# A change to a kernel

A Trainium2 kernel in raw Bass. Each change is traced through the code before it is run; then its result is given, and at the end why.

## The inputs

From the reference program:

~~~python
D_MODEL = 1024
BATCH = 1
SEQ = 256
DEPTH = 1
A_HEADS = 8
A_HEAD_DIM = 64
A_WIDTH = A_HEADS * A_HEAD_DIM
MOBA_BLOCK = 256
MOBA_TOPK = 3
MOBA_QCHUNK = 128
M_HEADS = 4
M_HEAD_DIM = 128
M_WIDTH = M_HEADS * M_HEAD_DIM
M_CONV = 4
M_CHUNK = 64
N_EXPERTS = 32
TOP_K = 4
D_FF = 1024
SWIGLU_LIMIT = 7.0
SWIGLU_ALPHA = 1.702
MOE_BLOCK = 256
ROPE_THETA = 10000.0
EPS = 1e-6
NEG = -1e30
IN_SIZES = (A_WIDTH, A_WIDTH, A_WIDTH, M_WIDTH, M_WIDTH, M_WIDTH, M_WIDTH, M_HEADS, M_HEADS, D_MODEL, D_MODEL)
IN_SPLITS = tuple(sum(IN_SIZES[:i + 1]) for i in range(len(IN_SIZES) - 1))
IN_COLS = sum(IN_SIZES)
kernel_name = 'hybrid_moba_mlstm_moe_block'
_drawn_inputs = setup_inputs
def setup_inputs(seed: int = 0) -> dict:
    key = jax.random.key(seed)
    ks = jax.random.split(key, 18)
    f32 = jnp.float32
    L = DEPTH
    def nrm(k, shape, scale):
        return jax.random.normal(k, shape, f32) * scale
    return {
        'x': nrm(ks[0], (BATCH, SEQ, D_MODEL), 1.0),
        'norm_mix_w': 1.0 + nrm(ks[1], (L, D_MODEL), 0.02),
        'w_in': nrm(ks[2], (L, D_MODEL, IN_COLS), D_MODEL ** -0.5),
        'm_conv_w': nrm(ks[3], (L, M_CONV, 2 * M_WIDTH), M_CONV ** -0.5),
        'm_conv_b': nrm(ks[4], (L, 2 * M_WIDTH), 0.01),
        'm_gate_bias': jnp.concatenate([nrm(ks[5], (L, M_HEADS), 0.1),
                                        3.0 + 3.0 * jax.random.uniform(ks[6], (L, M_HEADS), f32)], axis=-1),
        'm_head_norm_w': 1.0 + nrm(ks[7], (L, M_WIDTH), 0.02),
        'w_branch': nrm(ks[8], (L, A_WIDTH + M_WIDTH, D_MODEL), A_WIDTH ** -0.5),
        'w_out': nrm(ks[9], (L, D_MODEL, D_MODEL), D_MODEL ** -0.5),
        'norm_ffn_w': 1.0 + nrm(ks[10], (L, D_MODEL), 0.02),
        'w_router': nrm(ks[11], (L, D_MODEL, N_EXPERTS), D_MODEL ** -0.5),
        'b_router': nrm(ks[12], (L, N_EXPERTS), 0.01),
        'w_mlp1': nrm(ks[13], (L, N_EXPERTS, D_MODEL, 2 * D_FF), D_MODEL ** -0.5),
        'b_mlp1': nrm(ks[14], (L, N_EXPERTS, 2 * D_FF), 0.01),
        'w_mlp2': nrm(ks[15], (L, N_EXPERTS, D_FF, D_MODEL), D_FF ** -0.5),
        'b_mlp2': nrm(ks[16], (L, N_EXPERTS, D_MODEL), 0.01),
        'norm_final_w': 1.0 + nrm(ks[17], (D_MODEL,), 0.02),
    }
def setup_inputs(seed=0):
    import zlib
    import numpy as np
    out = dict(_drawn_inputs(seed))
    spreads = {}
    factors = {'m_conv_b': 3.531,
     'm_head_norm_w': 2.82,
     'b_mlp1': 8.0,
     'b_mlp2': 8.0,
     'norm_final_w': 2.869}
    for name, (base, spread) in spreads.items():
        noise = np.random.default_rng([zlib.crc32(name.encode()), seed]).standard_normal(out[name].shape)
        drawn = base * np.exp(spread * noise) if base else spread * noise
        out[name] = __import__('jax').numpy.asarray(drawn.astype(out[name].dtype))
    for name, factor in factors.items():
        out[name] = (out[name] * factor).astype(out[name].dtype)
    return out
~~~

## The kernel

This version passes the check below. Parts that the changes do not touch are left out, as marked.

~~~python
from contextlib import ExitStack
import numpy as np
import concourse.bass as bass
from concourse import mybir
F32 = mybir.dt.float32
I32 = mybir.dt.int32
ALU = mybir.AluOpType
ACT = mybir.ActivationFunctionType
AX = mybir.AxisListType.X
P = 128
S = 256
TT = S // P
D = 1024
KB = D // P
AH, ADH = 8, 64
MH, MDH = 4, 128
AW = AH * ADH
MW = MH * MDH
CONV = 4
E = 32
TOPK = 4
FF = 1024
C = 64
NR = S // C
LIMIT = 7.0
ALPHA = 1.702
EPS = 1e-6
NEG = -1e30
N = 512
O_MI = 3 * AW + 4 * MW
O_G = O_MI + 2 * MH
SLICES = ["mq", "mk", "mv", "aq", "ak", "av", "mo", "ga0", "ga1", "gm0", "gm1"]
COL = {"aq": 0, "ak": AW, "av": 2 * AW, "mq": 3 * AW, "mk": 3 * AW + MW, "mv": 3 * AW + 2 * MW,
       "mo": 3 * AW + 3 * MW, "ga0": O_G, "ga1": O_G + N, "gm0": O_G + 2 * N, "gm1": O_G + 3 * N}
SLOT = 2 * FF
RING = 12
Q_BRANCH = 2 * len(SLICES)
Q_OUT = Q_BRANCH + 4
Q_MOE = Q_OUT + 4
ITEMS = E + S * TOPK // C
PER_EXPERT = 12
assert RING == PER_EXPERT
K_ID, K_COS, K_SIN = 0, 128, 256
K_MASK, K_MASKT, K_LOWER, K_ONES = 320, 448, 576, 704
K_IOTA, K_SEL, K_END = 832, 1088, 1600
def constants():
    c = np.zeros((P, K_END), np.float32)
    p = np.arange(P)
    c[:, K_ID:K_ID + P] = np.eye(P)
    inv = np.float32(10000.0) ** (-np.arange(0, ADH, 2, dtype=np.float32) / np.float32(ADH))
    for t in range(TT):
        ang = (p + P * t).astype(np.float32)[:, None] * inv[None, :].astype(np.float32)
        c[:, K_COS + ADH * t:K_COS + ADH * (t + 1)] = np.tile(np.cos(ang), 2)
# ... lines 54 to 57 left out
    c[:, K_ONES:K_ONES + P] = 1.0
    c[:, K_IOTA:K_IOTA + S] = np.arange(S)
    for h in range(MH):
        c[h, K_SEL + P * h:K_SEL + P * (h + 1)] = 1.0
    return c
def slot_of(q):
    return q % RING
def build(nc, x, norm_mix_w, w_in, m_conv_w, m_conv_b, m_gate_bias, m_head_norm_w, w_branch, w_out,
          norm_ffn_w, w_router, b_router, w_mlp1, b_mlp1, w_mlp2, b_mlp2, norm_final_w, table, out):
    with ExitStack() as ctx:
        def sb(name, shape, dt=F32):
            return ctx.enter_context(nc.sbuf_tensor(name, shape, dt))
        def sem(name):
            return ctx.enter_context(nc.semaphore(name))
        ring = sb("ring", [P, RING, SLOT])
        cst = sb("cst", [P, K_END])
        xs = sb("xs", [P, TT, D])
        xn = sb("xn", [P, TT, D])
        xnT = sb("xnT", [P, KB, S])
        rows = sb("rows", [60, P])
        cols = sb("cols", [P, 60])
        gbias = sb("gbias", [MH, 2])
        wgate = sb("wgate", [P, KB, 2 * MH])
        wr = sb("wr", [P, KB, E])
        brt = sb("brt", [P, E])
        st = sb("st", [P, 16])
# ... lines 84 to 93 left out
        sgm = sb("sgm", [P, TT, D])
# ... lines 95 to 101 left out
        sg = sga[:, :, :].rearrange("p t (a s) -> p (t a) s", s=S)
        dg = smo[:, :, :].rearrange("p t (a s) -> p (t a) s", s=P)
        ps = wm[:, :, :, :].rearrange("p h b s -> p h (b s)")
        pt = mqk[:, :, :].rearrange("p a s -> p (a s)")[:, 0:4 * 3 * P].rearrange("p (a s) -> p a s", a=4)
        wffn = smo[:, :, :].rearrange("p t n -> p (t n)")
        wfin = av[:, :, :].rearrange("p t n -> p (t n)")
        lgT = rt[:, 0, 0:S]
        b1row = pre[0:1, :, :].rearrange("p a s -> p (a s)")[:, 0:2 * FF]
        yaT = pre[:, 0:4, 0:S]
        ymT = pre[:, 4:8, 0:S]
        mg = qk[:, :, :, :].rearrange("p a t n -> p (a t n)").rearrange("p (t n) -> p t n", t=TT)
        mgT = xnT
        lg = sb("lg", [P, TT, 6, E])
# ... lines 115 to 133 left out
        gatedT = smo[:, 0, 0:S]
        B = [ctx.enter_context(nc.psum_tensor(f"bank{i}", [P, N], F32)) for i in range(8)]
        s_wffn = sem("norm_ffn_w_in")
        s_x, s_cst, s_small, s_small2 = sem("x_in"), sem("constants_in"), sem("small_in"), sem("late_small_in")
        landed = [sem(f"slot{i}_landed") for i in range(RING)]
        slots_used = sem("slots_used")
        sumsq, meansq, root, rstd = sem("sumsq"), sem("meansq"), sem("root"), sem("rstd")
        xn_ready = sem("xn_ready")
        rows_turned, cols_ready = sem("rows_turned"), sem("cols_ready")
        xT_turned, xT_even, xT_odd = sem("xT_turned"), sem("xT_even"), sem("xT_odd")
        gates_done, grow, gexp = sem("gates_done"), sem("gate_rows"), sem("gate_exp")
        pads = sem("pads")
        taken = {n: sem(f"taken_{n}") for n in SLICES}
# ... lines 147 to 176 left out
        out_sem = sem("out_stored")
        ident = cst[:, K_ID:K_ID + P]
        ones = cst[:, K_ONES:K_ONES + P]
        def wcol(i):
            return cols[:, i:i + 1]
        NORM_MIX, NORM_FFN, CONV_W, CONV_B, HEAD_W = 0, 8, 16, 48, 56
        def slab(q, n):
            return ring[:, slot_of(q):slot_of(q) + n, :]
        def loads_before(q):
            return sum(1 for p in range(slot_of(q), q, RING) if p >= Q_BRANCH or p % 2 == 0)
        def wslice(n):
            return slab(2 * n, 2).rearrange("p a (k n) -> p (a k) n", n=N)
        def wblock(q0, b):
            return ring[:, slot_of(q0 + b // 2), (b % 2) * D:(b % 2 + 1) * D]
        w_in2, w_branch2, w_out2 = w_in[0], w_branch[0], w_out[0]
        block = ctx.enter_context(nc.Block())
        @block.sync
        def _(sp):
            sp.dma_start(xs[:, :, :], x[0].rearrange("(t p) d -> p t d", p=P)).then_inc(s_x, 16)
            sp.dma_start(cst[:, :], table[:, :]).then_inc(s_cst, 16)
            for n, name in enumerate(SLICES):
                if n == 1:
                    sp.wait_ge(s_small, 16 * 8)
                if 2 * n >= RING:
                    sp.wait_ge(slots_used, 2 * n + 2 - RING)
                src = w_in2[:, COL[name]:COL[name] + N].rearrange("(k p) n -> p k n", p=P)
                sp.dma_start(wslice(n), src).then_inc(landed[slot_of(2 * n)], 16)
            for q0, w in ((Q_BRANCH, w_branch2), (Q_OUT, w_out2)):
                for j in range(4):
                    sp.wait_ge(slots_used, q0 + j + 1 - RING)
                    dst = ring[:, slot_of(q0 + j), :].rearrange("p (b n) -> p b n", b=2)
                    src = w[2 * P * j:2 * P * (j + 1), :].rearrange("(b p) n -> p b n", p=P)
                    sp.dma_start(dst, src).then_inc(landed[slot_of(q0 + j)], 16)
            def expert(e, freed):
                for k in range(KB):
                    sp.wait_ge(slots_used, freed(k))
                    sp.dma_start(ring[:, slot_of(Q_MOE + k), :], w_mlp1[0, e, k * P:(k + 1) * P, :])\
                      .then_inc(landed[slot_of(Q_MOE + k)], 16)
                for j in range(4):
                    k = KB + j
                    sp.wait_ge(slots_used, freed(k))
                    dst = ring[:, slot_of(Q_MOE + k), :].rearrange("p (h n) -> p h n", h=2)
                    src = w_mlp2[0, e].rearrange("(h j p) n -> j p h n", h=2, j=4)[j]
                    sp.dma_start(dst, src).then_inc(landed[slot_of(Q_MOE + k)], 16)
            expert(0, lambda k: Q_MOE + k + 1 - RING)
            sp.wait_ge(tabled, 1)
            with sp.Fori(1, E) as e:
                before = sp.value_load(first_item[0:1, bass.ds(e, 1)], min_val=1, max_val=ITEMS - 1)
                expert(e, lambda k: before * PER_EXPERT + (Q_MOE - PER_EXPERT + k + 1))
            sp.wait_ge(out_sem, 16 * TT)
        @block.gpsimd
        def _(pool):
            pool.memset(pre[:, :, 0:3], 0.0).then_inc(pads, 1)
            pool.memset(vaug[:, :, :, MDH:MDH + 1], 1.0).then_inc(pads, 1)
            pool.wait_ge(merged, 2 * TT)
            pool.memset(yw, 0.0).then_inc(yw_zero, 1)
            pool.wait_ge(yw_zero, 1)
            for g in range(2):
                pool.dma_start(yw[g * C:g * C + E, :], b_mlp2[0, :, g * N:(g + 1) * N]).then_inc(b2_in, 16)
            pool.wait_ge(slots_used, Q_OUT)
            pool.dma_start(b1row, b_mlp1[0, 0:1, :]).then_inc(b1_in, 16)
            pool.wait_ge(tabled, 1)
            with pool.Fori(1, E) as e:
                before = pool.value_load(first_item[0:1, bass.ds(e, 1)], min_val=1, max_val=ITEMS - 1)
                pool.wait_ge(b1_free, before)
                pool.dma_start(b1row, b_mlp1[0, bass.ds(e, 1), :]).then_inc(b1_in, 16)
        @block.scalar
        def _(act):
# ... lines 245 to 256 left out
            def preload(func):
                nc.scalar.activation(warm[:, :], cst[0:1, K_ONES:K_ONES + 1], func).then_inc(warmed, 1)
            def norm_root(i):
                for t in range(TT):
                    if i:
                        act.wait_ge(resid, 2 * TT * (i - 1) + 2 * (t + 1))
                    nc.scalar.activation(xn[:, t, :], xs[:, t, :], ACT.Square, accum_out=st[:, t:t + 1])\
                      .then_inc(sumsq, 1)
                    act.wait_ge(meansq, TT * i + t + 1)
                    nc.scalar.activation(st[:, 4 + t:5 + t], st[:, 2 + t:3 + t], ACT.Sqrt).then_inc(root, 1)
            def take(name, outs, func=ACT.Copy):
                n = SLICES.index(name)
                act.wait_ge(slots_used, 2 * n + 2)
                for j in range(2):
                    src = B[2 * (n % 2) + j][:, :]
                    dst = outs(j)
                    if len(dst.shape) == 3:
                        src = src.rearrange("p (a b) -> p a b", a=dst.shape[1])
                    nc.scalar.activation(dst, src, func).then_inc(taken[name], 1)
            act.wait_ge(s_x, 16)
            norm_root(0)
            act.wait_ge(cols_ready, 1)
            for k in (2, 3, 6, 7):
                act.wait_ge(xT_turned, k // 2 + 1)
                nc.scalar.activation(xnT[:, k, :], B[4 + k // 2][:, (k % 2) * S:(k % 2 + 1) * S], ACT.Copy,
                                     scale=wcol(NORM_MIX + k)).then_inc(xT_odd, 1)
            act.wait_ge(grow, 3)
            nc.scalar.activation(gr[:, 3, :], gr[:, 2, :], ACT.Exp, scale=-1.0).then_inc(gexp, 1)
            act.wait_ge(grow, 4)
            nc.scalar.activation(gr[:, 3, :], gr[:, 3, :], ACT.Ln).then_inc(gexp, 1)
            act.wait_ge(pads, 2)
            take("mq", lambda j: pre[:, 2 * j:2 * j + 2, 3:3 + S])
            take("mk", lambda j: pre[:, MH + 2 * j:MH + 2 * j + 2, 3:3 + S])
            for g in range(2):
                act.wait_ge(conv, MH * CONV * (g + 1))
                nc.scalar.activation(sg[:, MH * g:MH * (g + 1), :], mqk[:, MH * g:MH * (g + 1), :], ACT.Sigmoid)\
                  .then_inc(silu_sig, 1)
            take("mv", lambda j: vaug[:, j, :, 0:MDH])
            act.wait_ge(gcols, 1)
            nc.scalar.activation(gcol[:, 1, :, :], B[6][:, 8:16].rearrange("p (t h) -> p t h", t=TT), ACT.Exp)\
              .then_inc(gcols_act, 1)
            act.wait_ge(diag, 1)
            for h in range(MH):
                off = B[4 + h // 2][:, (h % 2) * S + P:(h % 2) * S + 2 * P]
                for b, (src, s0) in enumerate(((dg[:, 2 * h, :], 0), (off, 0), (dg[:, 2 * h + 1, :], 1))):
                    nc.scalar.activation(wm[:, h, b, :], src, ACT.Exp, bias=gcol[:, 0, s0, h:h + 1]).then_inc(wexp, 1)
            take("av", lambda j: av[:, j, :])
            take("mo", lambda j: smo[:, j, :], ACT.Sigmoid)
            act.wait_ge(hnorm, 3)
            nc.scalar.activation(hs[:, 2, :, :], hs[:, 1, :, :], ACT.Sqrt).then_inc(hroot, 1)
            def softmax(h):
                act.wait_ge(nsmax, h + 1)
                if h >= 4:
                    act.wait_ge(p_turned, h - 3)
                for t in range(TT):
                    lo, hi = (0, P) if t == 0 else (P, 3 * P)
                    nc.scalar.activation(ps[:, h % 4, lo:hi], B[4 + h % 4][:, lo:hi], ACT.Exp,
                                         bias=am[:, h, 1, t:t + 1], scale=ADH ** -0.5,
                                         accum_out=am[:, h, 2, t:t + 1]).then_inc(probs, 1)
            for h in range(4):
                softmax(h)
            take("ga0", lambda j: sga[:, j, 0:N], ACT.Sigmoid)
            take("ga1", lambda j: sga[:, j, N:D], ACT.Sigmoid)
            for h in range(4, AH):
                softmax(h)
            take("gm0", lambda j: sgm[:, j, 0:N], ACT.Sigmoid)
            take("gm1", lambda j: sgm[:, j, N:D], ACT.Sigmoid)
            act.wait_ge(ym, 3)
            act.dma_start(wffn, norm_ffn_w[0:1, :].broadcast_to([P, D])).then_inc(s_wffn, 16)
            act.wait_ge(apv, 4)
            act.dma_start(wfin, norm_final_w.rearrange("(a d) -> a d", a=1).broadcast_to([P, D]))\
               .then_inc(s_small2, 16)
# ... lines 329 to 336 left out
            for t in range(TT):
                act.wait_ge(xT_turned, 4 + 2 * t + 2)
                nc.scalar.activation(xnT[:, 4:8, t * P:(t + 1) * P],
                                     B[5 + 2 * t][:, :].rearrange("p (k s) -> p k s", k=4), ACT.Copy).then_inc(xT_odd, 1)
            preload(ACT.Exp)
            act.wait_ge(neg_top, 1)
            for t in range(TT):
                nc.scalar.activation(lg[:, t, 2, :], lg[:, t, 0, :], ACT.Exp, bias=mx8[:, t, 8:9]).then_inc(rexp, 1)
            def take_xg(ready):
                act.wait_ge(gath, ready)
                nc.scalar.activation(xg, B[6][:, :], ACT.Copy).then_inc(xg_out, 1)
            take_xg(1)
            items = act.value_load(first_item[0:1, E:E + 1], min_val=1, max_val=ITEMS - 1)
            with act.Fori(0, items) as i:
                act.wait_ge(glu_ready, i + 1)
                nc.scalar.activation(sig, glu, ACT.Sigmoid, scale=ALPHA).then_inc(sig_ready, 1)
                take_xg(i + 2)
                act.wait_ge(turned_b, i + 1)
                nc.scalar.activation(actT[:, 2:4, :], B[4][:, 0:2 * P].rearrange("p (j c) -> p j c", j=2), ACT.Copy)\
                  .then_inc(actT_b, 1)
                act.wait_ge(slots_used, i * PER_EXPERT + (Q_MOE + PER_EXPERT))
                nc.scalar.activation(yw, B[7][:, :], ACT.Copy).then_inc(yw_ready, 1)
            preload(ACT.Sqrt)
            norm_root(2)
# ... lines 361 to 364 left out
        def _(pe):
            mm = nc.tensor.matmul
            def turn():
                pe.wait_ge(xn_ready, TT)
                for k in range(KB):
                    for t in range(TT):
                        last = nc.tensor.transpose(B[4 + k // 2][:, (k % 2) * S + t * P:(k % 2) * S + (t + 1) * P],
                                                   xn[:, t, k * P:(k + 1) * P], ident)
                    if k % 2:
                        last.then_inc(xT_turned, 1)
            def turn_tile(t):
                pe.wait_ge(xn_ready, TT + t + 1)
                for k in range(KB):
                    last = nc.tensor.transpose(B[4 + 2 * t + k // 4][:, (k % 4) * P:(k % 4 + 1) * P],
                                               xn[:, t, k * P:(k + 1) * P], ident)
                    if k % 4 == 3:
                        last.then_inc(xT_turned, 1)
            def project(n):
                name = SLICES[n]
                w = wslice(n)
                pe.wait_ge(landed[slot_of(2 * n)], 16 * (loads_before(2 * n) + 1))
                if n >= 2:
                    pe.wait_ge(taken[SLICES[n - 2]], 2)
                for j in range(2):
                    bank = B[2 * (n % 2) + j]
                    if n < 2:
                        for f in range(2):
                            for k in range(KB):
                                last = mm(bank[:, f * S:(f + 1) * S], w[:, k, (2 * j + f) * P:(2 * j + f + 1) * P],
                                          xnT[:, k, :], start=(k == 0), stop=(k == KB - 1))
                    else:
                        for k in range(KB):
                            last = mm(bank[:, :], xnT[:, k, j * P:(j + 1) * P], w[:, k, :],
                                      start=(k == 0), stop=(k == KB - 1))
                last.then_inc(slots_used, 2)
            pe.wait_ge(s_cst, 16)
            pe.wait_ge(s_small, 16 * 8)
            nc.tensor.transpose(B[0][:, 0:60], rows[:, :], ident[0:60, 0:60]).then_inc(rows_turned, 1)
            turn()
            pe.wait_ge(cols_ready, 1)
            pe.wait_ge(xT_even, 4)
            pe.wait_ge(xT_odd, 4)
            project(0)
            for g in range(2):
                for k in range(KB):
                    last = mm(B[4 + g][0:MH, 0:S], wgate[:, k, g * MH:(g + 1) * MH], xnT[:, k, :],
                              start=(k == 0), stop=(k == KB - 1))
                last.then_inc(gates_done, 1)
            project(1)
            pe.wait_ge(grow, 10)
            for h in range(MH):
                mm(B[4 + h // 2][:, (h % 2) * S:(h % 2 + 1) * S], cst[0:MH, K_SEL + P * h:K_SEL + P * (h + 1)],
                   gr[:, 6, :], start=True, stop=True).then_inc(mbc, 1)
            for g, row in enumerate((5, 7)):
                for t in range(TT):
# ... lines 420 to 434 left out
            for h in range(MH):
# ... lines 436 to 438 left out
                mm(o[:, S:S + MDH + 1], wm[:, h, 1, :], vaug[:, 0, h, :], start=True, stop=False)
                mm(o[:, S:S + MDH + 1], wm[:, h, 2, :], vaug[:, 1, h, :], start=False, stop=True).then_inc(mpv, 1)
            project(5)
            project(6)
# ... lines 443 to 450 left out
            def scores(h):
                o, r = B[4 + h % 4], (h % 2) * ADH
                if h >= 4:
                    pe.wait_ge(yaT_ready, 2)
                    pe.wait_ge(pT_ready, 4)
                q, k = qkT[r:r + ADH, h // 2, :], qkT[r:r + ADH, 4 + h // 2, :]
                mm(o[:, 0:P], q[:, 0:P], k[:, 0:P], start=True, stop=True)
                mm(o[:, P:3 * P], q[:, P:S], k[:, :], start=True, stop=True).then_inc(scored, 1)
            def turn_probs(h):
                pe.wait_ge(pnorm, 2 * h + 2)
                for b in range(3):
                    last = nc.tensor.transpose(B[4 + h % 4][:, b * P:(b + 1) * P], ps[:, h % 4, b * P:(b + 1) * P], ident)
                last.then_inc(p_turned, 1)
            def attend(h):
                pe.wait_ge(pT_ready, h + 1)
                o = B[4 + (h - h % 2) % 4][(h % 2) * ADH:(h % 2 + 1) * ADH, :]
                v = av[:, :, h * ADH:(h + 1) * ADH]
                p = pt[:, h % 4, :]
                mm(o[:, 0:P], v[:, 0, :], p[:, 0:P], start=True, stop=True)
                mm(o[:, P:S], v[:, 0, :], p[:, P:2 * P], start=True, stop=False)
                last = mm(o[:, P:S], v[:, 1, :], p[:, 2 * P:3 * P], start=False, stop=True)
                if h % 2:
                    last.then_inc(apv, 1)
# ... lines 474 to 505 left out
            for j in range(4):
                pe.wait_ge(landed[slot_of(Q_BRANCH + j)], 16 * (loads_before(Q_BRANCH + j) + 1))
            for c in range(2 * TT):
                t, n = c // 2, c % 2
                if c < 2:
                    pe.wait_ge(taken[SLICES[9 + c]], 2)
                    pe.wait_ge(yaT_ready, 4)
                else:
# ... lines 514 to 522 left out
                else:
                    last.then_inc(slots_used, 4)
            for t in range(TT):
                for k in range(KB):
# ... lines 527 to 533 left out
            for j in range(4):
                pe.wait_ge(landed[slot_of(Q_OUT + j)], 16 * (loads_before(Q_OUT + j) + 1))
            for c in range(2 * TT):
                t, n = c // 2, c % 2
# ... lines 538 to 546 left out
                else:
                    last.then_inc(slots_used, 4)
            turn_tile(1)
            pe.wait_ge(s_small2, 16 * 2)
            pe.wait_ge(xT_even, 6)
            pe.wait_ge(xT_odd, 6)
            for a in range(2):
                for j in range(4):
# ... lines 555 to 564 left out
            mm(B[4][0:1, 0:E], ones[:, 0:1], sel[0], start=True, stop=False)
            mm(B[4][0:1, 0:E], ones[:, 0:1], sel[1], start=False, stop=True).then_inc(counted, 1)
            mm(B[6][:, 0:E], lower, sel[0], start=True, stop=True)
            mm(B[6][:, E:2 * E], lower, sel[1], start=True, stop=False)
            mm(B[6][:, E:2 * E], ones, sel[0], start=False, stop=True).then_inc(ranked, 1)
            def gather(ready):
                pe.wait_ge(onehot, ready)
                for t in range(TT):
                    for g in range(2):
                        last = mm(B[6][g * C:(g + 1) * C, :], oneh[:, t, :], xn[:, t, g * N:(g + 1) * N],
                                  start=(t == 0), stop=(t == TT - 1), skip_group_check=True)
                last.then_inc(gath, 1)
            def turn_gates(ready):
                pe.wait_ge(gated_ready, ready)
                for t in range(TT):
                    last = nc.tensor.transpose(B[5][:, t * P:(t + 1) * P], gated[:, t, :], ident)
                last.then_inc(gt_turned, 1)
            def turn_rows(ready):
                pe.wait_ge(xg_out, ready)
                for j in range(4):
                    last = nc.tensor.transpose(B[6][:, j * P:(j + 1) * P], xg[:, j * P:(j + 1) * P], ident)
                last.then_inc(xg_turned, 1)
            def scatter():
                for t in range(TT):
                    for g in range(2):
                        for c in range(2):
                            o = c * C
                            last = mm(B[2 * t + g][o:o + C, :], gatedT[g * C:(g + 1) * C, t * P + o:t * P + o + C],
                                      yw[g * C:(g + 1) * C, :], start=False, stop=False, skip_group_check=True)
                last.then_inc(scat, 1)
# ... lines 595 to 603 left out
            with pe.Fori(0, items) as i:
# ... lines 605 to 614 left out
                for k in range(KB):
                    q = slot_of(Q_MOE + k)
                    if k == 1:
                        pe.wait_ge(yw_ready, i + 1)
                    pe.wait_ge(landed[q], e * 16 + 16 * (loads_before(Q_MOE + k) + 1))
                    for u in range(2):
                        for g in range(2):
                            last = mm(B[4 + u][g * C:(g + 1) * C, :], xgT[:, k % 4, k // 4, :],
                                      ring[:, q, u * FF + g * N:u * FF + (g + 1) * N],
                                      start=False, stop=(k == KB - 1), skip_group_check=True)
                    last.then_inc(slots_used, 1)
                scatter()
                gather(2 * i + 4)
# ... lines 628 to 634 left out
                for j in range(4):
# ... lines 636 to 641 left out
                    q = slot_of(Q_MOE + KB + j)
                    pe.wait_ge(landed[q], e * 16 + 16 * (loads_before(Q_MOE + KB + j) + 1))
                    for h in range(2):
                        for g in range(2):
                            last = mm(B[7][g * C:(g + 1) * C, :], actT[:, j, h * C:(h + 1) * C],
                                      ring[:, q, h * D + g * N:h * D + (g + 1) * N],
                                      start=(j == 0 and h == 0), stop=(j == 3 and h == 1), skip_group_check=True)
                    last.then_inc(slots_used, 1)
            pe.wait_ge(gT_ready, items + 1)
            pe.wait_ge(yw_ready, items + 1)
# ... lines 652 to 655 left out
        def _(dve):
            v = nc.vector
            def norm(i, t):
                n = TT * i + t + 1
                dve.wait_ge(sumsq, n)
                v.tensor_scalar(st[:, 2 + t:3 + t], st[:, t:t + 1], 1.0 / D, EPS, ALU.mult, ALU.add).then_inc(meansq, 1)
                dve.wait_ge(root, n)
                v.reciprocal(st[:, 6 + t:7 + t], st[:, 4 + t:5 + t]).then_inc(rstd, 1)
                dve.wait_ge(rstd, n)
            dve.wait_ge(s_x, 16)
            for t in range(TT):
                norm(0, t)
                v.tensor_scalar(xn[:, t, :], xs[:, t, :], st[:, 6 + t:7 + t], None, ALU.mult).then_inc(xn_ready, 1)
            dve.wait_ge(rows_turned, 1)
            v.tensor_copy(cols[:, :], B[0][:, 0:60]).then_inc(cols_ready, 1)
            dve.wait_ge(cols_ready, 1)
            for k in (0, 1, 4, 5):
                dve.wait_ge(xT_turned, k // 2 + 1)
                v.tensor_scalar(xnT[:, k, :], B[4 + k // 2][:, (k % 2) * S:(k % 2 + 1) * S], wcol(NORM_MIX + k),
                                None, ALU.mult).then_inc(xT_even, 1)
            dve.wait_ge(gates_done, 2)
            for g in range(2):
                v.tensor_scalar(gr[:, g, :], B[4 + g][0:MH, 0:S], gbias[:, g:g + 1], None, ALU.add).then_inc(grow, 1)
            dve.wait_ge(grow, 2)
            v.scalar_tensor_tensor(out=gr[:, 2, :], in0=gr[:, 1, :], scalar=-1.0, in1=gr[:, 1, :],
                                   op0=ALU.mult, op1=ALU.max).then_inc(grow, 1)
            dve.wait_ge(gexp, 1)
            v.tensor_scalar(gr[:, 3, :], gr[:, 3, :], 1.0, None, ALU.add).then_inc(grow, 1)
            dve.wait_ge(gexp, 2)
            v.scalar_tensor_tensor(out=gr[:, 4, :], in0=gr[:, 1, :], scalar=0.0, in1=gr[:, 3, :],
                                   op0=ALU.min, op1=ALU.subtract).then_inc(grow, 1)
            dve.wait_ge(grow, 5)
            v.tensor_tensor_scan(gr[:, 2, :], gr[:, 4, :], gr[:, 4, :], 0.0, ALU.add, ALU.bypass).then_inc(grow, 1)
            dve.wait_ge(grow, 6)
            v.tensor_tensor(gr[:, 5, :], gr[:, 0, :], gr[:, 2, :], ALU.subtract).then_inc(grow, 1)
            dve.wait_ge(grow, 7)
            v.tensor_tensor_scan(gr[:, 4, :], gr[:, 5, :], gr[:, 5, :], 0.0, ALU.max, ALU.bypass).then_inc(grow, 1)
            dve.wait_ge(grow, 8)
            v.tensor_scalar(gr[:, 6, :], gr[:, 4, :], -1.0, None, ALU.mult).then_inc(grow, 1)
            v.scalar_tensor_tensor(out=gr[:, 7, :], in0=gr[:, 2, :], scalar=-1.0, in1=gr[:, 4, :],
                                   op0=ALU.mult, op1=ALU.subtract).then_inc(grow, 1)
            def convolve(g):
                dve.wait_ge(taken["mk" if g else "mq"], 2)
                for j in range(CONV - 1, -1, -1):
                    for b in range(MH * g, MH * (g + 1)):
                        w = wcol(CONV_W + 2 * MH * j + b)
                        if j == CONV - 1:
                            v.tensor_scalar(mqk[:, b, :], pre[:, b, j:j + S], w, wcol(CONV_B + b), ALU.mult, ALU.add)\
                             .then_inc(conv, 1)
                        else:
                            dve.wait_ge(conv, MH * CONV * g + MH * (CONV - 2 - j) + (b - MH * g) + 1)
                            v.scalar_tensor_tensor(out=mqk[:, b, :], in0=pre[:, b, j:j + S], scalar=w,
                                                   in1=mqk[:, b, :], op0=ALU.mult, op1=ALU.add).then_inc(conv, 1)
            def silu_mul(g):
                dve.wait_ge(silu_sig, g + 1)
                for b in range(MH * g, MH * (g + 1)):
                    v.scalar_tensor_tensor(out=mqk[:, b, :], in0=mqk[:, b, :], scalar=MDH ** -0.5 if g else 1.0,
                                           in1=sg[:, b, :], op0=ALU.mult, op1=ALU.mult).then_inc(silu, 1)
            def rotate(g):
                name = "ak" if g else "aq"
                n = SLICES.index(name)
                dve.wait_ge(slots_used, 2 * n + 2)
                for t in range(TT):
                    src = B[2 * (n % 2) + t][:, :].rearrange("p (h d) -> p h d", h=AH)
# ... lines 720 to 723 left out
                    o = qk[:, g, t, :].rearrange("p (h d) -> p h d", h=AH)
                    v.tensor_tensor(a, src, cos, ALU.mult).then_inc(rope_step, 1)
                    v.tensor_tensor(b[:, :, 32:64], src[:, :, 0:32], sin, ALU.mult).then_inc(rope_step, 1)
                    v.tensor_tensor(b[:, :, 0:32], src[:, :, 32:64], sin, ALU.mult).then_inc(taken[name], 1)
                    dve.wait_ge(rope_step, 4 * (TT * g + t) + 2)
                    dve.wait_ge(taken[name], t + 1)
                    v.tensor_tensor(o[:, :, 0:32], a[:, :, 0:32], b[:, :, 0:32], ALU.subtract).then_inc(rope_step, 1)
                    v.tensor_tensor(o[:, :, 32:64], a[:, :, 32:64], b[:, :, 32:64], ALU.add).then_inc(rope_step, 1)
                    dve.wait_ge(rope_step, 4 * (TT * g + t) + 4)
# ... lines 733 to 756 left out
            for h in range(MH):
                dve.wait_ge(mpv, h + 1)
                o = B[4 + h][:, :].rearrange("p (t n) -> p t n", t=TT)
                den = o[:, :, MDH]
                v.tensor_scalar(dn[:, h, 2, :], den, -1.0, None, ALU.mult).then_inc(mden, 1)
                dve.wait_ge(mden, 4 * h + 1)
                v.tensor_tensor(dn[:, h, 0, :], den, dn[:, h, 2, :], ALU.max).then_inc(mden, 1)
# ... lines 764 to 794 left out
            def head_max(h):
                dve.wait_ge(scored, h + 1)
                o = B[4 + h % 4]
                for t in range(TT):
                    d = o[:, 2 * P * t:2 * P * t + P]
                    v.tensor_tensor(d, d, mask, ALU.add).then_inc(masked, 1)
                dve.wait_ge(masked, 2 * h + 2)
                for t in range(TT):
                    lo, hi = (0, P) if t == 0 else (P, 3 * P)
                    v.tensor_reduce(am[:, h, 0, t:t + 1], o[:, lo:hi], AX, ALU.max).then_inc(smax, 1)
                dve.wait_ge(smax, 2 * h + 2)
                v.tensor_scalar(am[:, h, 1, :], am[:, h, 0, :], -ADH ** -0.5, None, ALU.mult).then_inc(nsmax, 1)
            def head_norm(h):
                dve.wait_ge(probs, 2 * h + 2)
                v.reciprocal(am[:, h, 3, :], am[:, h, 2, :]).then_inc(psum_r, 1)
                dve.wait_ge(psum_r, h + 1)
                for t in range(TT):
                    lo, hi = (0, P) if t == 0 else (P, 3 * P)
                    v.tensor_scalar(ps[:, h % 4, lo:hi], ps[:, h % 4, lo:hi], am[:, h, 3, t:t + 1], None, ALU.mult)\
                     .then_inc(pnorm, 1)
            def take_pT(h):
                dve.wait_ge(p_turned, h + 1)
                if h >= 4:
                    dve.wait_ge(apv, 2)
                v.tensor_copy(pt[:, h % 4, :], B[4 + h % 4][:, 0:3 * P]).then_inc(pT_ready, 1)
            def take_yaT(j):
                dve.wait_ge(apv, j + 1)
                v.tensor_copy(yaT[:, j, :], B[4 + 2 * (j % 2)][:, 0:S]).then_inc(yaT_ready, 1)
# ... lines 823 to 831 left out
            for b in range(MH):
                dve.wait_ge(ym_turned, b // 2 + 1)
                v.tensor_scalar(ymT[:, b, :], B[4 + b // 2 * 2 + 1][:, (b % 2) * S:(b % 2 + 1) * S], wcol(HEAD_W + b),
                                None, ALU.mult).then_inc(ymT_ready, 1)
            dve.wait_ge(taken["gm1"], 2)
            for c in range(2 * TT):
# ... lines 838 to 840 left out
                else:
                    dve.wait_ge(slots_used, Q_OUT)
                cut = slice(n * N, (n + 1) * N)
                v.tensor_tensor(sga[:, t, cut], B[2 - 2 * (c % 2)][:, :], sga[:, t, cut], ALU.mult).then_inc(gated_br, 1)
                v.tensor_tensor(sgm[:, t, cut], B[2 - 2 * (c % 2) + 1][:, :], sgm[:, t, cut], ALU.mult).then_inc(gated_br, 1)
                dve.wait_ge(gated_br, 2 * c + 2)
                v.tensor_tensor(mg[:, t, cut], sga[:, t, cut], sgm[:, t, cut], ALU.add).then_inc(merged, 1)
            for t in range(TT):
                for n in range(2):
# ... lines 850 to 853 left out
                    else:
                        dve.wait_ge(slots_used, Q_MOE)
                    v.tensor_tensor(xs[:, t, cut], B[c][:, :], xs[:, t, cut], ALU.add).then_inc(resid, 1)
                norm(1, t)
# ... lines 858 to 861 left out
                v.tensor_copy(xnT[:, 0:4, t * P:(t + 1) * P], B[4 + 2 * t][:, :].rearrange("p (k s) -> p k s", k=4))\
                 .then_inc(xT_even, 1)
            for c in range(2 * TT):
                v.memset(B[c][:, :], 0.0).then_inc(opened, 1)
# ... lines 866 to 880 left out
            v.memset(mx8[:, :, TOPK:8], 3.0e38).then_inc(router_step, 1)
            v.tensor_scalar(mx8[:, :, 8:9], mx8[:, :, 0:1], -1.0, None, ALU.mult).then_inc(neg_top, 1)
            dve.wait_ge(router_step, 4)
            for t in range(TT):
# ... lines 885 to 910 left out
            def place(e, i):
                after = dve.value_load(first_item[0:1, bass.ds(e + 1, 1)], min_val=1, max_val=ITEMS)
                r = nc.s_assert_within(after - 1 - i, 0, NR - 1, skip_runtime_bounds_check_because=
                                       "an expert has 1 to NR tiles, by the sum that made the table")
                return cst[:, bass.ds(r * C + K_IOTA, C)], [pos[:, t, bass.ds(e, 1)] for t in range(TT)]
            def one_hots(e, i):
                places, at = place(e, i)
                for t in range(TT):
                    v.tensor_scalar(oneh[:, t, :], places, at[t], None, ALU.is_equal).then_inc(onehot, 1)
            def take_xgT(ready):
                dve.wait_ge(xg_turned, ready)
                v.tensor_copy(xgT, B[6][:, :].rearrange("p (j g s) -> p j g s", j=4, g=2)).then_inc(xg_ready, 1)
# ... lines 923 to 988 left out
_INS = ["x", "norm_mix_w", "w_in", "m_conv_w", "m_conv_b", "m_gate_bias", "m_head_norm_w", "w_branch", "w_out",
        "norm_ffn_w", "w_router", "b_router", "w_mlp1", "b_mlp1", "w_mlp2", "b_mlp2", "norm_final_w"]
def kernel(**inputs):
# ... lines 992 to 995 left out
    for name in _INS:
        a = np.ascontiguousarray(inputs[name])
        arrays[f"in_{name}_dram"] = a
        args.append(nc.dram_tensor(f"in_{name}_dram", a.shape, mybir.dt.from_np(a.dtype), kind="ExternalInput").ap())
    table = constants()
    arrays["table_dram"] = table
    args.append(nc.dram_tensor("table_dram", table.shape, F32, kind="ExternalInput").ap())
    args.append(nc.dram_tensor("out_dram", (1, S, D), F32, kind="ExternalOutput").ap())
# ... lines 1004 to 1007 left out
~~~

## The check

Each version is built for the chip and then run in the instruction-level simulator with its race detector on. The run must end, and the outputs must be finite and agree with the reference within bounds. A version can fail by a data race, a semaphore race, a deadlock, NaN or inf, wrong values, a read of memory that it has not written, or a refusal by the build. The simulator fills memory that was never written with NaN and refuses most reads of bytes that still belong to an earlier tile.

## Change 1, to the kernel above

~~~diff
--- before.py
+++ after.py
@@ -3,6 +3,7 @@
 import concourse.bass as bass
 from concourse import mybir
 F32 = mybir.dt.float32
+F32R = mybir.dt.float32r
 I32 = mybir.dt.int32
 ALU = mybir.AluOpType
 ACT = mybir.ActivationFunctionType
@@ -34,12 +35,17 @@
        "mo": 3 * AW + 3 * MW, "ga0": O_G, "ga1": O_G + N, "gm0": O_G + 2 * N, "gm1": O_G + 3 * N}
 SLOT = 2 * FF
 RING = 12
+HALF = SLOT // N
 Q_BRANCH = 2 * len(SLICES)
 Q_OUT = Q_BRANCH + 4
 Q_MOE = Q_OUT + 4
 ITEMS = E + S * TOPK // C
 PER_EXPERT = 12
 assert RING == PER_EXPERT
+MIX_RING = 7
+SLOTS = [q % MIX_RING for q in range(Q_MOE - 1)] + [MIX_RING]
+SLOTS += list(range(MIX_RING + 1, RING)) + SLOTS[Q_BRANCH:Q_MOE]
+assert sorted(SLOTS[Q_MOE:]) == list(range(RING))
 K_ID, K_COS, K_SIN = 0, 128, 256
 K_MASK, K_MASKT, K_LOWER, K_ONES = 320, 448, 576, 704
 K_IOTA, K_SEL, K_END = 832, 1088, 1600
@@ -61,7 +67,7 @@
         c[h, K_SEL + P * h:K_SEL + P * (h + 1)] = 1.0
     return c
 def slot_of(q):
-    return q % RING
+    return SLOTS[q]
 def build(nc, x, norm_mix_w, w_in, m_conv_w, m_conv_b, m_gate_bias, m_head_norm_w, w_branch, w_out,
           norm_ffn_w, w_router, b_router, w_mlp1, b_mlp1, w_mlp2, b_mlp2, norm_final_w, table, out):
     with ExitStack() as ctx:
@@ -69,11 +75,17 @@
             return ctx.enter_context(nc.sbuf_tensor(name, shape, dt))
         def sem(name):
             return ctx.enter_context(nc.semaphore(name))
+        base = -(-nc.sbuf_base // 32) * 32
         ring = sb("ring", [P, RING, SLOT])
         cst = sb("cst", [P, K_END])
         xs = sb("xs", [P, TT, D])
         xn = sb("xn", [P, TT, D])
+        xhi_at = -(-nc.sbuf_base // 32) * 32
         xnT = sb("xnT", [P, KB, S])
+        xhi = nc.alloc_sbuf_tensor_at("xhi", [P, KB, S], F32R, offset=xhi_at)
+        xlo = nc.alloc_sbuf_tensor_at("xlo", [P, KB, S], F32R, offset=base + 4 * SLOT * MIX_RING)
+        whi = nc.alloc_sbuf_tensor_at("whi", [P, 2, HALF, N], F32R, offset=base + 4 * SLOT * (MIX_RING + 1))
+        wlo = nc.alloc_sbuf_tensor_at("wlo", [P, 2, HALF, N], F32R, offset=base + 4 * SLOT * (MIX_RING + 3))
         rows = sb("rows", [60, P])
         cols = sb("cols", [P, 60])
         gbias = sb("gbias", [MH, 2])
@@ -105,6 +117,7 @@
         pt = mqk[:, :, :].rearrange("p a s -> p (a s)")[:, 0:4 * 3 * P].rearrange("p (a s) -> p a s", a=4)
         wffn = smo[:, :, :].rearrange("p t n -> p (t n)")
         wfin = av[:, :, :].rearrange("p t n -> p (t n)")
+        xT32 = sgm[:, :, :].rearrange("p a (b s) -> p (a b) s", s=S)
         lgT = rt[:, 0, 0:S]
         b1row = pre[0:1, :, :].rearrange("p a s -> p (a s)")[:, 0:2 * FF]
         yaT = pre[:, 0:4, 0:S]
@@ -137,6 +150,8 @@
         s_x, s_cst, s_small, s_small2 = sem("x_in"), sem("constants_in"), sem("small_in"), sem("late_small_in")
         landed = [sem(f"slot{i}_landed") for i in range(RING)]
         slots_used = sem("slots_used")
+        hi_ready, hi_used, lo_ready = sem("w_hi_ready"), sem("w_hi_used"), sem("w_lo_ready")
+        xh_even, xh_odd, xl_even, xl_odd = sem("x_hi_even"), sem("x_hi_odd"), sem("x_lo_even"), sem("x_lo_odd")
         sumsq, meansq, root, rstd = sem("sumsq"), sem("meansq"), sem("root"), sem("rstd")
         xn_ready = sem("xn_ready")
         rows_turned, cols_ready = sem("rows_turned"), sem("cols_ready")
@@ -180,12 +195,10 @@
         def wcol(i):
             return cols[:, i:i + 1]
         NORM_MIX, NORM_FFN, CONV_W, CONV_B, HEAD_W = 0, 8, 16, 48, 56
-        def slab(q, n):
-            return ring[:, slot_of(q):slot_of(q) + n, :]
         def loads_before(q):
-            return sum(1 for p in range(slot_of(q), q, RING) if p >= Q_BRANCH or p % 2 == 0)
-        def wslice(n):
-            return slab(2 * n, 2).rearrange("p a (k n) -> p (a k) n", n=N)
+            return SLOTS[:q].count(SLOTS[q])
+        def raw(u):
+            return ring[:, slot_of(u), :].rearrange("p (k n) -> p k n", n=N)
         def wblock(q0, b):
             return ring[:, slot_of(q0 + b // 2), (b % 2) * D:(b % 2 + 1) * D]
         w_in2, w_branch2, w_out2 = w_in[0], w_branch[0], w_out[0]
@@ -194,16 +207,20 @@
         def _(sp):
             sp.dma_start(xs[:, :, :], x[0].rearrange("(t p) d -> p t d", p=P)).then_inc(s_x, 16)
             sp.dma_start(cst[:, :], table[:, :]).then_inc(s_cst, 16)
-            for n, name in enumerate(SLICES):
-                if n == 1:
+            for u in range(Q_BRANCH):
+                if u == 2:
                     sp.wait_ge(s_small, 16 * 8)
-                if 2 * n >= RING:
-                    sp.wait_ge(slots_used, 2 * n + 2 - RING)
-                src = w_in2[:, COL[name]:COL[name] + N].rearrange("(k p) n -> p k n", p=P)
-                sp.dma_start(wslice(n), src).then_inc(landed[slot_of(2 * n)], 16)
+                if u >= MIX_RING:
+                    sp.wait_ge(lo_ready, u - MIX_RING + 1)
+                c, k0 = COL[SLICES[u // 2]], (u % 2) * HALF * P
+                src = w_in2[k0:k0 + HALF * P, c:c + N].rearrange("(k p) n -> p k n", p=P)
+                sp.dma_start(raw(u), src).then_inc(landed[slot_of(u)], 16)
             for q0, w in ((Q_BRANCH, w_branch2), (Q_OUT, w_out2)):
                 for j in range(4):
-                    sp.wait_ge(slots_used, q0 + j + 1 - RING)
+                    if slot_of(q0 + j) == MIX_RING:
+                        sp.wait_ge(slots_used, Q_BRANCH)
+                    else:
+                        sp.wait_ge(lo_ready, q0 + j - MIX_RING + 1)
                     dst = ring[:, slot_of(q0 + j), :].rearrange("p (b n) -> p b n", b=2)
                     src = w[2 * P * j:2 * P * (j + 1), :].rearrange("(b p) n -> p b n", p=P)
                     sp.dma_start(dst, src).then_inc(landed[slot_of(q0 + j)], 16)
@@ -218,7 +235,7 @@
                     dst = ring[:, slot_of(Q_MOE + k), :].rearrange("p (h n) -> p h n", h=2)
                     src = w_mlp2[0, e].rearrange("(h j p) n -> j p h n", h=2, j=4)[j]
                     sp.dma_start(dst, src).then_inc(landed[slot_of(Q_MOE + k)], 16)
-            expert(0, lambda k: Q_MOE + k + 1 - RING)
+            expert(0, lambda k: (Q_BRANCH, Q_OUT, Q_MOE)[k // 4])
             sp.wait_ge(tabled, 1)
             with sp.Fori(1, E) as e:
                 before = sp.value_load(first_item[0:1, bass.ds(e, 1)], min_val=1, max_val=ITEMS - 1)
@@ -228,6 +245,18 @@
         def _(pool):
             pool.memset(pre[:, :, 0:3], 0.0).then_inc(pads, 1)
             pool.memset(vaug[:, :, :, MDH:MDH + 1], 1.0).then_inc(pads, 1)
+            for b in range(2):
+                k = slice(4 * b + 2, 4 * b + 4)
+                pool.wait_ge(xh_odd, 2 * b + 2)
+                pool.wait_ge(xT_odd, 2 * b + 2)
+                nc.gpsimd.tensor_tensor(xlo[:, k, :], xT32[:, k, :], xhi[:, k, :].bitcast(F32), ALU.subtract)\
+                  .then_inc(xl_odd, 1)
+            for u in range(Q_BRANCH):
+                pool.wait_ge(hi_ready, u + 1)
+                if u >= 2:
+                    pool.wait_ge(slots_used, u - 1)
+                nc.gpsimd.tensor_tensor(wlo[:, u % 2], raw(u), whi[:, u % 2].bitcast(F32), ALU.subtract)\
+                  .then_inc(lo_ready, 1)
             pool.wait_ge(merged, 2 * TT)
             pool.memset(yw, 0.0).then_inc(yw_zero, 1)
             pool.wait_ge(yw_zero, 1)
@@ -273,24 +302,37 @@
                     if len(dst.shape) == 3:
                         src = src.rearrange("p (a b) -> p a b", a=dst.shape[1])
                     nc.scalar.activation(dst, src, func).then_inc(taken[name], 1)
+            def split(*units):
+                for u in units:
+                    act.wait_ge(landed[slot_of(u)], 16 * (loads_before(u) + 1))
+                    if u >= 2:
+                        act.wait_ge(hi_used, u - 1)
+                    nc.scalar.activation(whi[:, u % 2], raw(u), ACT.Copy).then_inc(hi_ready, 1)
             act.wait_ge(s_x, 16)
             norm_root(0)
+            split(0)
             act.wait_ge(cols_ready, 1)
             for k in (2, 3, 6, 7):
                 act.wait_ge(xT_turned, k // 2 + 1)
-                nc.scalar.activation(xnT[:, k, :], B[4 + k // 2][:, (k % 2) * S:(k % 2 + 1) * S], ACT.Copy,
-                                     scale=wcol(NORM_MIX + k)).then_inc(xT_odd, 1)
+                src = B[4 + k // 2][:, (k % 2) * S:(k % 2 + 1) * S]
+                nc.scalar.activation(xhi[:, k, :], src, ACT.Copy, scale=wcol(NORM_MIX + k)).then_inc(xh_odd, 1)
+                nc.scalar.activation(xT32[:, k, :], src, ACT.Copy, scale=wcol(NORM_MIX + k)).then_inc(xT_odd, 1)
+            split(1, 2, 3)
             act.wait_ge(grow, 3)
             nc.scalar.activation(gr[:, 3, :], gr[:, 2, :], ACT.Exp, scale=-1.0).then_inc(gexp, 1)
             act.wait_ge(grow, 4)
             nc.scalar.activation(gr[:, 3, :], gr[:, 3, :], ACT.Ln).then_inc(gexp, 1)
             act.wait_ge(pads, 2)
             take("mq", lambda j: pre[:, 2 * j:2 * j + 2, 3:3 + S])
+            split(4, 5)
             take("mk", lambda j: pre[:, MH + 2 * j:MH + 2 * j + 2, 3:3 + S])
             for g in range(2):
+                if g:
+                    split(6)
                 act.wait_ge(conv, MH * CONV * (g + 1))
                 nc.scalar.activation(sg[:, MH * g:MH * (g + 1), :], mqk[:, MH * g:MH * (g + 1), :], ACT.Sigmoid)\
                   .then_inc(silu_sig, 1)
+            split(7)
             take("mv", lambda j: vaug[:, j, :, 0:MDH])
             act.wait_ge(gcols, 1)
             nc.scalar.activation(gcol[:, 1, :, :], B[6][:, 8:16].rearrange("p (t h) -> p t h", t=TT), ACT.Exp)\
@@ -300,7 +342,9 @@
                 off = B[4 + h // 2][:, (h % 2) * S + P:(h % 2) * S + 2 * P]
                 for b, (src, s0) in enumerate(((dg[:, 2 * h, :], 0), (off, 0), (dg[:, 2 * h + 1, :], 1))):
                     nc.scalar.activation(wm[:, h, b, :], src, ACT.Exp, bias=gcol[:, 0, s0, h:h + 1]).then_inc(wexp, 1)
+            split(8, 9, 10, 11, 12, 13)
             take("av", lambda j: av[:, j, :])
+            split(14, 15)
             take("mo", lambda j: smo[:, j, :], ACT.Sigmoid)
             act.wait_ge(hnorm, 3)
             nc.scalar.activation(hs[:, 2, :, :], hs[:, 1, :, :], ACT.Sqrt).then_inc(hroot, 1)
@@ -315,10 +359,17 @@
                                          accum_out=am[:, h, 2, t:t + 1]).then_inc(probs, 1)
             for h in range(4):
                 softmax(h)
+                if h == 1:
+                    split(16)
+            split(17)
             take("ga0", lambda j: sga[:, j, 0:N], ACT.Sigmoid)
+            split(18, 19)
             take("ga1", lambda j: sga[:, j, N:D], ACT.Sigmoid)
             for h in range(4, AH):
                 softmax(h)
+                if h == 5:
+                    split(20)
+            split(21)
             take("gm0", lambda j: sgm[:, j, 0:N], ACT.Sigmoid)
             take("gm1", lambda j: sgm[:, j, N:D], ACT.Sigmoid)
             act.wait_ge(ym, 3)
@@ -380,34 +431,46 @@
                     if k % 4 == 3:
                         last.then_inc(xT_turned, 1)
             def project(n):
-                name = SLICES[n]
-                w = wslice(n)
-                pe.wait_ge(landed[slot_of(2 * n)], 16 * (loads_before(2 * n) + 1))
                 if n >= 2:
                     pe.wait_ge(taken[SLICES[n - 2]], 2)
-                for j in range(2):
-                    bank = B[2 * (n % 2) + j]
-                    if n < 2:
-                        for f in range(2):
-                            for k in range(KB):
-                                last = mm(bank[:, f * S:(f + 1) * S], w[:, k, (2 * j + f) * P:(2 * j + f + 1) * P],
-                                          xnT[:, k, :], start=(k == 0), stop=(k == KB - 1))
-                    else:
-                        for k in range(KB):
-                            last = mm(bank[:, :], xnT[:, k, j * P:(j + 1) * P], w[:, k, :],
-                                      start=(k == 0), stop=(k == KB - 1))
-                last.then_inc(slots_used, 2)
+                for u in (2 * n, 2 * n + 1):
+                    for part, (w, x) in enumerate(((whi, xhi), (whi, xlo), (wlo, xhi))):
+                        if part == 0:
+                            pe.wait_ge(hi_ready, u + 1)
+                        if part == 2:
+                            pe.wait_ge(lo_ready, u + 1)
+                        if u < 2:
+                            pe.wait_ge((xh_even, xl_even, xh_even)[part], (2, 1, 2)[part] * (u + 1))
+                            pe.wait_ge((xh_odd, xl_odd, xh_odd)[part], (2, 1, 2)[part] * (u + 1))
+                        for j in range(2):
+                            bank = B[2 * (n % 2) + j]
+                            first, end = part == 0 and u % 2 == 0, part == 2 and u % 2 == 1
+                            if n < 2:
+                                for f in range(2):
+                                    for k in range(HALF):
+                                        last = mm(bank[:, f * S:(f + 1) * S],
+                                                  w[:, u % 2, k, (2 * j + f) * P:(2 * j + f + 1) * P],
+                                                  x[:, (u % 2) * HALF + k, :], start=(first and f == 0 and k == 0),
+                                                  stop=(end and k == HALF - 1), skip_group_check=True)
+                            else:
+                                for k in range(HALF):
+                                    last = mm(bank[:, :], x[:, (u % 2) * HALF + k, j * P:(j + 1) * P],
+                                              w[:, u % 2, k, :], start=(first and k == 0),
+                                              stop=(end and k == HALF - 1))
+                        if part == 1:
+                            last.then_inc(hi_used, 1)
+                    last.then_inc(slots_used, 1)
             pe.wait_ge(s_cst, 16)
             pe.wait_ge(s_small, 16 * 8)
             nc.tensor.transpose(B[0][:, 0:60], rows[:, :], ident[0:60, 0:60]).then_inc(rows_turned, 1)
             turn()
             pe.wait_ge(cols_ready, 1)
+            project(0)
             pe.wait_ge(xT_even, 4)
             pe.wait_ge(xT_odd, 4)
-            project(0)
             for g in range(2):
                 for k in range(KB):
-                    last = mm(B[4 + g][0:MH, 0:S], wgate[:, k, g * MH:(g + 1) * MH], xnT[:, k, :],
+                    last = mm(B[4 + g][0:MH, 0:S], wgate[:, k, g * MH:(g + 1) * MH], xT32[:, k, :],
                               start=(k == 0), stop=(k == KB - 1))
                 last.then_inc(gates_done, 1)
             project(1)
@@ -671,8 +734,15 @@
             dve.wait_ge(cols_ready, 1)
             for k in (0, 1, 4, 5):
                 dve.wait_ge(xT_turned, k // 2 + 1)
-                v.tensor_scalar(xnT[:, k, :], B[4 + k // 2][:, (k % 2) * S:(k % 2 + 1) * S], wcol(NORM_MIX + k),
-                                None, ALU.mult).then_inc(xT_even, 1)
+                src = B[4 + k // 2][:, (k % 2) * S:(k % 2 + 1) * S]
+                v.tensor_scalar(xhi[:, k, :], src, wcol(NORM_MIX + k), None, ALU.mult).then_inc(xh_even, 1)
+                v.tensor_scalar(xT32[:, k, :], src, wcol(NORM_MIX + k), None, ALU.mult).then_inc(xT_even, 1)
+                if k % 2:
+                    pair = slice(k - 1, k + 1)
+                    dve.wait_ge(xh_even, k // 4 * 2 + 2)
+                    dve.wait_ge(xT_even, k // 4 * 2 + 2)
+                    v.tensor_tensor(xlo[:, pair, :], xT32[:, pair, :], xhi[:, pair, :].bitcast(F32), ALU.subtract)\
+                     .then_inc(xl_even, 1)
             dve.wait_ge(gates_done, 2)
             for g in range(2):
                 v.tensor_scalar(gr[:, g, :], B[4 + g][0:MH, 0:S], gbias[:, g:g + 1], None, ALU.add).then_inc(grow, 1)
~~~

### Trace

1. The diff in order.
- Constants: `F32R`, `HALF = 4`, `MIX_RING = 7`, and a `SLOTS` table that `slot_of` now reads.
- Buffers: `xhi` laid over `xnT`; `xlo`, `whi`, `wlo` laid over ring slots 7, 8-9, 10-11; `xT32` is a view of `sgm`.
- Semaphores: `hi_ready`, `hi_used`, `lo_ready`, `xh_even`, `xh_odd`, `xl_even`, `xl_odd`. `loads_before` counts in `SLOTS`, and `raw(u)` replaces `wslice`.
- SP: 22 half-slice loads, which wait on `lo_ready` from unit 7 on; branch, out and expert 0 waits are altered.
- Pool: `xlo` odd pairs, then 22 `wlo` subtractions.
- ACT: `split` writes `whi`; the odd blocks write `xhi` and `xT32`.
- PE: `project` runs three parts per unit; the gate matmuls read `xT32`.
- DVE: the even blocks write `xhi`, `xT32` and `xlo`.

2. Slots. Q_BRANCH = 22, Q_OUT = 26, Q_MOE = 30. Entries 0..28 are q % 7 and entry 29 is 7. The appended ones are 8, 9, 10, 11, then `SLOTS[22:30]` = 1, 2, 3, 4, 5, 6, 0, 7. The sort gives 0..11, so the assertion holds, and the list has 42 entries, enough for Q_MOE + 11.

3. Overlay sizes per partition. One slot is 2048 * 4 = 8192 bytes. `xlo` is 8 * 256 * 4 = 8192, which is slot 7. `whi` is 2 * 4 * 512 * 4 = 16384, slots 8-9, and `wlo` likewise takes 10-11. `xhi` equals `xnT` in size, and both sit at the same rounded address if the allocator rounds to 32 bytes, as the expression assumes. No printed line contradicts it.

4. SP reuse of raw slots. Unit 7 goes to slot 0 after `lo_ready` 1, unit 21 to slot 0 after `lo_ready` 15. `lo_ready` u+1 follows Pool's read of `raw(u)`, which waits `hi_ready` u+1, so ACT's read is finished too. Branch q = 22 (slot 1, last unit 15) waits for 22 - 7 + 1 = 16. Out q = 28 (slot 0, unit 21) waits for 22. q = 29 lands over `xlo` and waits `slots_used` 22, after every projection. These are all covered.

5. Expert 0: k = 0..3 overwrite `whi`/`wlo` after `slots_used` 22; unit 21's part 2 waited `lo_ready` 22, so Pool's last read is done as well. k = 4..7 (slots 1-4, branch weights) wait 26; k = 8..11 (slots 5, 6, 0, 7, out weights) wait 30. Later experts keep the k order. Landed counts: slot 1 at Q_MOE + 4 has prior loads 1, 8, 15, 22, thus 4; each load now increments by 16. The counts agree.

6. `xhi`, `xlo` and `xT32` before the first read. In unit 0, part 0 waits `xh_even` 2 and `xh_odd` 2, meaning k = 0, 1 and 2, 3. Part 1 waits `xl_even` 1 and `xl_odd` 1, the pairs 0-1 and 2-3. Unit 1 waits 4 and 2. The gates wait `xT_even` 4 and `xT_odd` 4. `sgm` is not refilled before `take("gm0")`, after `slots_used` 20, and PE issued the gates earlier in its in-order matmul stream. Nothing is read unwritten here.

7. PSUM accumulation with n < 2. `start` is set only for part 0, even u, f = 0, k = 0. Per the Trainium skill's PSUM page a first matmul clears the bits over the whole 2 KiB bank for the quadrants it writes, and a later one overwrites where the bit is clear. Columns 256..511 (f = 1) therefore overwrite at their first matmul and then add. For n >= 2 one start per bank suffices. The values come out as hi*hi + hi*lo + lo*hi.

8. Buffers `wlo`: before unit u, Pool waits `slots_used` u - 1, so PE has finished unit u - 2 through part 2, the reader of the same half. That is closed.

9. Buffers `whi`: who reads them? PE in parts 0 and 1, and Pool in `raw(u), whi[:, u % 2].bitcast(F32)`. ACT's rewrite is `act.wait_ge(hi_used, u - 1)`. `hi_used` comes from `if part == 1: last.then_inc(hi_used, 1)`. Does that imply Pool's read of unit u - 2 has ended?
- Take u = 2, half 0. ACT needs `hi_used` 1, which PE raises after unit 0 part 1. Part 1 waits nothing on `lo_ready`; that wait stands under `part == 2`.
- Before unit 0 part 1, Pool is known only to have raised `xl_odd` 1. It still has the second `xlo` pair and then the subtraction of unit 0, which reads `whi[:, 0]`.
- So ACT's `activation(whi[:, 0], raw(2), ...)` and Pool's read of `whi[:, 0]` have no order between them.

10. Does another wait close it? ACT's `landed[slot_of(2)]` follows a load with no wait on Pool (u < MIX_RING; only `s_small`). In `split(1, 2, 3)` no other wait lies between. For u = 3: `hi_used` 2 means unit 1 part 1, which PE reached after unit 0 part 2, so `lo_ready` 1 holds, but reading `whi[:, 1]` for unit 1 needs `lo_ready` 2. A middle trip, u = 9: `hi_used` 8 is unit 7 part 1, giving `lo_ready` 7 by unit 6; the load of unit 9 waited `lo_ready` 3. Pool's unit 7 needs `lo_ready` 8, so that stays open too. Last, u = 21: `hi_used` 20 gives `lo_ready` 19, while 20 is needed. The gap is always one unit.

11. Could timing hide it? The detector looks at ordering, not only at the interleaving that occurred. Pool's subtraction of 2048 elements is also slow: the Trainium skill's GPSIMD page gives 4497 ns for a two-input add of that length.

12. Liveness. ACT's `split(4, 5)` sits after `take("mq")` (`slots_used` 2) and needs `hi_used` 3 and 4 from `project(1)`, whose units 2 and 3 were split beforehand. `split(13)` needs `hi_used` 12, unit 11, split just before it. `split(15)` needs 14, unit 13 of `project(6)`. No cycle appears; the placements of projects 2-4 and 7-10 are left out.

13. Operand legality: Pool touches only SBUF; the `F32R` operands come in pairs in each matmul, and outputs are 4-byte PSUM. `alloc_sbuf_tensor_at` and `bitcast` are builder calls whose checks are not printed.

14. Weighing: the one fault found is the unordered overwrite of `whi` by ACT against Pool's read, first at unit 2 and recurring at later units. Stale values might also result, but the unordered pair is met first. A data race is forecast.

Verdict before the run: it fails with a data race (chance of passing: 6 in 100).

### Result

The version failed with a data race.

~~~text
RaceCondition: Single-core race (core 0)
WRITE(whi_51) without proper synchronization with prior op READ(whi_51) which is Pool instruction #10, but this WRITE is only synchronized with Pool instructions through #8.
Prior Instruction I-267 :  PL TensorTensor wait:S[w_hi_ready]>=1 out=[dt.float32r@wlo_52_set:[[4096, 128], [1, 2048]]] in=[dt.float32@ring_set:[[24576, 128], [1, 2048]], dt.float32@whi_51_set:[[4096, 128], [1, 2048]]] op=AluOpType.subtract  update:S[w_lo_ready]++1
Current Instruction I-402 : ACT Activation wait:S[w_hi_used]>=1 out=[dt.float32r@whi_51_set:[[4096, 128], [1, 2048]]] in=[dt.float32@ring_set+4096:[[24576, 128], [1, 2048]], 0, 1, 0] func=ActivationFunctionType.Copy  update:S[w_hi_ready]++1
~~~

## Trying a fix

Step 9 found this: Pool's I-267, instruction #10, reads `whi` for unit 0; ACT's I-402 rewrites it for unit 2 after only `w_hi_used` >= 1, ordered through Pool #8. `split` must also wait for Pool's unit u - 2, at every u >= 2.

~~~diff
--- before.py
+++ after.py
@@ -308,4 +308,5 @@
                     if u >= 2:
                         act.wait_ge(hi_used, u - 1)
+                        act.wait_ge(lo_ready, u - 1)
                     nc.scalar.activation(whi[:, u % 2], raw(u), ACT.Copy).then_inc(hi_ready, 1)
             act.wait_ge(s_x, 16)
~~~

Pool raises `lo_ready` to u - 1 when its read of unit u - 2 ends, so both readers of the `whi` half precede the rewrite. Pool needs `hi_ready` u - 1, already raised, and `slots_used` u - 3, which precedes the `hi_used` count in PE order, so no cycle arises. The residual risk is a second fault in the aliased buffers or left-out lines that the race hid; the printed waits there appear sufficient. Chance of passing: 86 in 100.

The patched version passed the check.

The passing run shows that the added wait closes the reported pair and that the check found no other fault behind it; the patched version was not run on a chip. The patch cures the fault and keeps all of the change; ACT only gives up a rewrite before Pool has read. Raising `hi_used` in part 2, after PE's `lo_ready` wait, would be another place to mend, not tried here.

## Why change 1 failed

The rule is that a rewrite of a buffer must be ordered after every reader of it, on whichever engine. That engines synchronise only through semaphores comes from the Trainium skill's architecture page; the missing edge comes from the code. Before the change, PE alone read the weight slices, and SP reloaded their slots after PE's `slots_used`.

On a chip an early overwrite would make `wlo` the difference of `raw(0)` and another unit's high part: harm is possible there (not run).

The trace in hindsight. The forecast was right, by the right cause. Step 9 decided it. Step 10's recount holds as far as `hi_used` goes, but its "always" also rests on lines left out: ACT also waits on `diag` before units 8 and 9 and on `nsmax` before units 16, 17, 20 and 21, and the DVE and PE lines behind those waits are partly left out; unit 2, the reported one, has no such wait. Step 3 rested on the allocator's rounding, step 12 on PE lines left out, and step 11 on how the detector judges; the message confirms step 11's view. The patched version settles for the simulator the overlay, liveness and operand doubts of steps 3, 12 and 13. Step 14's word "stale" is wrong: a Pool read that came after the rewrite would find a later unit's high part, a value too new.

To carry over. When a reused buffer has readers on more than one engine, check that each rewrite is ordered after the last read by each of them; here a count raised by PE did not cover Pool's latest read of the same half.
